# A change to a kernel

A Trainium2 kernel in raw Bass. Each change is traced through the code before it is run; then its result is given, and at the end why.

## The inputs

From the reference program:

~~~python
D_MODEL = 1024
BATCH = 1
SEQ = 512
DEPTH = 2
HEAD_DIM = 64
N_HEADS = D_MODEL // HEAD_DIM
ATTN_DIM = N_HEADS * HEAD_DIM
D_FF = 256 * ((8 * D_MODEL // 3 + 255) // 256)
ROPE_THETA = 10000.0
RMS_EPS = 1e-6
N_A_LAYERS = DEPTH // 2
N_B_LAYERS = DEPTH - N_A_LAYERS
MOBA_BLOCK = 256
MOBA_TOPK = 3
MOBA_Q_CHUNK = 16
DILATED_BRANCHES = ((128, 1), (512, 4), (2048, 16))
N_BRANCHES = len(DILATED_BRANCHES)
N_SUBLAYERS = 3
kernel_name = "yoco_moba_longnet_macaron_adaln"
_drawn_inputs = setup_inputs
def setup_inputs(seed: int = 0) -> dict:
    key = jax.random.key(seed)
    ks = jax.random.split(key, 17)
    D, F = D_MODEL, D_FF
    def w(k, shape, fan_in, gain=1.0):
        return jax.random.normal(k, shape, jnp.float32) * (gain * fan_in ** -0.5)
    def norm_gain(k, shape):
        return 1.0 + 0.05 * jax.random.normal(k, shape, jnp.float32)
    return {
        "x": jax.random.normal(ks[0], (BATCH, SEQ, D), jnp.float32),
        "c": jax.random.normal(ks[1], (BATCH, D), jnp.float32),
        "ada_w": w(ks[2], (DEPTH, D, N_SUBLAYERS * 3 * D), D, 0.5),
        "ada_b": 0.02 * jax.random.normal(ks[3], (DEPTH, N_SUBLAYERS * 3 * D), jnp.float32),
        "norm_g": norm_gain(ks[4], (DEPTH, N_SUBLAYERS, D)),
        "ffn_w_gate": w(ks[5], (DEPTH, 2, D, F), D),
        "ffn_w_up": w(ks[6], (DEPTH, 2, D, F), D),
        "ffn_w_down": w(ks[7], (DEPTH, 2, F, D), F),
        "moba_w_qkv": w(ks[8], (N_A_LAYERS, D, 3 * ATTN_DIM), D),
        "moba_w_o": w(ks[9], (N_A_LAYERS, ATTN_DIM, D), ATTN_DIM),
        "kv_ada_w": w(ks[10], (D, 2 * D), D, 0.5),
        "kv_ada_b": 0.02 * jax.random.normal(ks[11], (2 * D,), jnp.float32),
        "kv_norm_g": norm_gain(ks[12], (D,)),
        "kv_w": w(ks[13], (D, N_BRANCHES * 2 * ATTN_DIM), D),
        "dil_w_q": w(ks[14], (N_B_LAYERS, D, N_BRANCHES * ATTN_DIM), D),
        "dil_w_o": w(ks[15], (N_B_LAYERS, ATTN_DIM, D), ATTN_DIM),
        "final_g": norm_gain(ks[16], (D,)),
    }
def setup_inputs(seed=0):
    import zlib
    import numpy as np
    out = dict(_drawn_inputs(seed))
    spreads = {}
    factors = {'ada_b': 2.789, 'norm_g': 3.48, 'kv_ada_b': 8.0, 'kv_norm_g': 8.0}
    for name, (base, spread) in spreads.items():
        noise = np.random.default_rng([zlib.crc32(name.encode()), seed]).standard_normal(out[name].shape)
        drawn = base * np.exp(spread * noise) if base else spread * noise
        out[name] = __import__('jax').numpy.asarray(drawn.astype(out[name].dtype))
    for name, factor in factors.items():
        out[name] = (out[name] * factor).astype(out[name].dtype)
    return out
~~~

## The kernel

This version passes the check below. Parts that the changes do not touch are left out, as marked.

~~~python
from contextlib import ExitStack
import numpy as np
import concourse.bass as bass
from concourse import mybir
F32 = mybir.dt.float32
F32R = mybir.dt.float32r
BF16 = mybir.dt.bfloat16
ALU = mybir.AluOpType
ACT = mybir.ActivationFunctionType
P = 128
D = 1024
S = 512
F = 2816
HEADS = 16
HD = 64
# ... lines 16 to 18 left out
TT = S // P
G = HEADS // 4
HALF = HD // 2
NB = 3
UNIT = 1024
PAIR = 256
# ... lines 25 to 45 left out
FIRST_COLS = 2 * P
# ... lines 47 to 60 left out
STEPS, EARLY, PRE = 16, 4, 6
# ... lines 62 to 67 left out
READ_OUT = {"mixA": {1: ((0, 0),), 2: ((0, 1),), 7: ((1, 0),), 8: ((1, 1),), 15: ((2, 0), (2, 1))},
# ... lines 69 to 72 left out
OUT_K = 6
OUT_N = OUT_K * P
# ... lines 75 to 85 left out
TAIL_BANK = {"woA": (0, 1, 2, 3, 4, 6, 5, 0), "woB": (0, 1, 2, 4, 5, 6, 7, 0)}
# ... lines 87 to 89 left out
def build(nc, x_t, c_col, ada_first, ada, ada_bias, gains, gate_up, down, mixa_w, kv_w, mixb_w, cos_t, sin_t,
          mask_a, mask_b, ident_in, out):
    with ExitStack() as ctx:
        def sem(name):
            return ctx.enter_context(nc.semaphore(name))
        def sb(stack, name, shape, dt=F32):
            return stack.enter_context(nc.sbuf_tensor(name, shape, dt))
# ... lines 97 to 104 left out
        ident = sb(ctx, "ident", [P, P])
# ... lines 106 to 133 left out
        with ExitStack() as mixer_space:
            cos = sb(mixer_space, "cos", [P, S])
            sin = sb(mixer_space, "sin", [P, S])
            rotated = sb(mixer_space, "rotated", [P, 2, S])
            rot_st = sb(mixer_space, "rot_st", [P, 2, 2, S], F32R)
            v_out = sb(mixer_space, "v_out", [P, 4, TT, 2, HD], F32R)
            q_st = sb(mixer_space, "q_st", [P, 2, NB, S], F32R)
            k_hi = sb(mixer_space, "k_hi", [P, 2, NB, S], F32R)
# ... lines 142 to 149 stand in the diff
            m_b = sb(mixer_space, "m_b", [P, TT, 6 * P], BF16)
            negmax = sb(mixer_space, "negmax", [P, 2])
            denom = sb(mixer_space, "denom", [P, 4])
            rdenom = sb(mixer_space, "rdenom", [P, 2])
        ps = ctx.enter_context(nc.psum_tensor("ps", [P, 8, 512], F32))
        flat = ps[:].rearrange("p b n -> p (b n)")
        rb = ps[:, 4, :]
        stat = ps[:, 5, 0:TT]
        first_ps = [ps[:, (6, 7, 5)[k % 3], 0:2] for k in range(KT)]
        ada_ps = flat[:, 6 * 512:6 * 512 + ADA_W]
# ... lines 160 to 165 stand in the diff
            return nc.dram_tensor(name, shape, F32, kind="Internal").ap()
        dram_q = {"A": scratch("qa", (G, 1, 2, 2, P, S)), "B": scratch("qb", (G, NB, 2, 2, P, S))}
        dram_k = {"A": scratch("ka", (G, 1, 2, 2, P, S)), "B": scratch("kb", (G, NB, 2, 2, P, S))}
        dram_v = {"A": scratch("va", (G, 1, 4, P, TT * 2 * HD)), "B": scratch("vb", (G, NB, 4, P, TT * 2 * HD))}
        w_landed = [sem("w_landed0"), sem("w_landed1")]
        w_hi_done = sem("w_hi_done")
# ... lines 172 to 197 left out
        q_direct = sem("q_direct")
        q_landed, k_landed, v_landed = sem("q_landed"), sem("k_landed"), sem("v_landed")
        rot_hi_done, rot_lo_done = sem("rot_hi_done"), sem("rot_lo_done")
        v_hi_done = sem("v_hi_done")
        rb_kept_done = sem("rb_kept_done")
        s_done, negmax_done, exp_done = sem("s_done"), sem("negmax_done"), sem("exp_done")
# ... lines 204 to 209 stand in the diff
        h_read = sem("h_read")
        y_done, out_stored = sem("y_done"), sem("out_stored")
        carrier = sem("carrier")
        def classes(ap):
            return ap.rearrange("p (c l) -> p c l", c=4)
        def by_class(ap):
            return ap.rearrange("p (l c) -> p c l", c=4)
        def h_count(name):
            order = ("ffn0", "mixA", "woA", "ffn1", "kv", "ffn2", "mixB", "woB", "ffn3")
# ... lines 219 to 221 left out
        def groups(eng, is_a, group):
# ... lines 223 to 231 left out
        def w_split_hi(act, u, slot, n=UNIT, first=False):
# ... lines 233 to 235 left out
            nc.scalar.copy(w_hi[:, slot, 0:n], w_raw[:, slot, 0:n]).then_inc(w_hi_done, 1)
# ... lines 237 to 244 left out
        def pe_k_tile(bank, slot, k4, in_hi, in_lo, k, last_k):
            for j in range(2):
                cols = slice(k4 * PAIR + j * P, k4 * PAIR + (j + 1) * P)
                mm = three_passes(ps[:, bank + j, :], w_hi[:, slot, cols], w_lo[:, slot, cols],
                                  in_hi[:, k, :], in_lo[:, k, :], k == 0, k == last_k)
            return mm
        def pe_k_tile_v(bank, slot, k4, k, last_k, in_hi=h_hi, in_lo=h_lo):
            cols = slice(k4 * PAIR, (k4 + 1) * PAIR)
            for t in range(TT):
                o = ps[:, bank + t // 2, (t % 2) * PAIR:(t % 2 + 1) * PAIR]
                tokens = slice(t * P, (t + 1) * P)
                mm = three_passes(o, in_hi[:, k, tokens], in_lo[:, k, tokens],
# ... lines 257 to 264 left out
        def pe_first_stats(pe):
            pe.wait_ge(sq_taken, KT - 1)
            for t in range(TT):
                mm = nc.tensor.matmul(stat[:, t:t + 1], tmp[:, 2, t * P:(t + 1) * P], ones[:, 0:1],
                                      start=True, stop=True)
            mm.then_inc(stat_done, 1)
        def pe_first_col(pe, k):
            if k in FIRST_ON_PE:
                pe.wait_ge(first_landed[2 * k + 1], 16)
                for half in range(2):
                    for r in range(FIRST_ROWS):
                        cols = slice(r * FIRST_COLS + half * P, r * FIRST_COLS + (half + 1) * P)
# ... lines 277 to 280 left out
            for v in range(2 * k, 2 * k + (1 if k in FIRST_ON_PE else 2)):
                for half in range(2):
                    mm = nc.tensor.matmul(first_ps[k][:, half:half + 1],
                                          ada0[:, v, half * P:(half + 1) * P], ones[:, 0:1],
                                          start=k not in FIRST_ON_PE and v % 2 == 0 and half == 0, stop=True, skip_group_check=True)
            mm.then_inc(col_summed, 1)
            if k == KT - 1:
                pe.sem_inc(ada_summed, 2)
        def pe_first_pairs(pe):
            for k in range(KT):
# ... lines 291 to 296 left out
                for pair in range(2):
                    for half in range(2):
                        c = (2 * pair + k % 2) * PAIR + half * P
                        mm = three_passes(ps[:, 2 * pair + half, :], w_hi[:, j % 2, c:c + P],
                                          w_lo[:, j % 2, c:c + P], h_hi[:, k, :], h_lo[:, k, :],
                                          k == 0, k == KT - 1)
                    if k == KT - 1 and pair == 0:
                        mm.then_inc(first_pair, 1)
                if k % 2 == 1:
                    mm.then_inc(unit_used, 1)
                if k + 2 < KT:
                    pe_first_col(pe, k + 2)
        def pe_stats(pe, r, name=None):
# ... lines 310 to 315 left out
            for t in range(TT):
                mm = nc.tensor.matmul(stat[:, t:t + 1], tmp[:, 2, t * P:(t + 1) * P], ones[:, 0:1],
                                      start=True, stop=True)
            mm.then_inc(stat_done, 1)
# ... lines 320 to 326 left out
        def pe_ada_sum(pe, block):
            pe.wait_ge(ada_added, adds_before(block) + KT)
            pe.wait_ge(mod_ready, block)
            for n in range(KT):
                cols = slice(n * P, (n + 1) * P)
                mm = nc.tensor.transpose(ada_ps[:, cols], ada_acc[:, cols], ident[:])
            mm.then_inc(ada_summed, 1)
        def pe_pair(pe, u0, pair, bank, ks, in_hi, in_lo, k_ready=None, between=None):
            last_k, k = sum(ks) - 1, 0
            for j, kn in enumerate(ks):
# ... lines 337 to 339 left out
                for k4 in range(kn):
                    if k_ready is not None:
                        k_ready(pe, k)
                    mm = pe_k_tile(bank, j % 2, k4, in_hi, in_lo, k, last_k)
                    k += 1
                mm.then_inc(unit_used, 1)
# ... lines 346 to 389 left out
        def pe_out_part(pe, name, part):
            tile, ks = part
            if ks[0] == 0:
                out_unit_ready(pe, name, tile)
                if tile < 3:
                    pe.wait_ge(pair_free, PAIR0[name] + (1 if tile < (2 if name == "woA" else 1) else 2))
                else:
                    pe.wait_ge(part_added, (0 if name == "woA" else KT) + tile - 2)
            for k in ks:
                if tile == 0 and k < OUT_BY_POOL:
                    pe.wait_ge(out_in_low, (0 if name == "woA" else OUT_BY_POOL) + k + 1)
                elif tile == 0:
                    pe.wait_ge(h_lo_done, h_count(name) + k + 1)
                cols = slice(k * P, (k + 1) * P)
                mm = three_passes(ps[:, tile % 3, :], w_hi[:, tile % 2, cols], w_lo[:, tile % 2, cols],
                                  h_hi[:, k, :], h_lo[:, k, :], k == 0, k == OUT_K - 1)
            if ks[-1] == OUT_K - 1:
                mm.then_inc(unit_used, 1)
        def pe_out_tail(pe, name, tile, k):
            slot, c = tile // 4, (tile % 4 * 2 + k - OUT_K) * P
            if k == OUT_K:
                if tile % 4 == 0:
                    out_unit_ready(pe, name, 8 + slot)
                if tile == 0:
                    pe.wait_ge(h_lo_done, h_count(name) + OUT_K + 1)
                scored = G * STEPS * (1 if name == "woA" else 2)
                if tile < 3:
# ... lines 417 to 424 stand in the diff
                    pe.wait_ge(o_done, scored)
            elif tile == 0:
                pe.wait_ge(h_lo_done, h_count(name) + KT)
            mm = three_passes(ps[:, TAIL_BANK[name][tile], :], w_hi[:, slot, c:c + P], w_lo[:, slot, c:c + P],
                              h_hi[:, k, :], h_lo[:, k, :], k == OUT_K, k == KT - 1)
            if k == KT - 1:
                mm.then_inc(unit_used if tile % 4 == 3 else tile_done, 1)
        def pe_kv(pe):
# ... lines 433 to 436 left out
            with pe.Fori(0, G * NB // 2) as i:
                pe_pair(pe, i * 8 + u0, i * 4 + p0 - 2, 0, FULL_KS, kv_h_hi, kv_h_lo, h_ready)
                pe_pair(pe, i * 8 + u0 + 2, i * 4 + p0 - 1, 2, FULL_KS, kv_h_hi, kv_h_lo)
                for j in range(4):
# ... lines 441 to 444 left out
                    for k in (2 * j, 2 * j + 1):
                        cols = slice(k % 2 * 2 * PAIR, (k % 2 + 1) * 2 * PAIR)
                        for t in range(TT):
                            tokens = slice(t * P, (t + 1) * P)
                            mm = three_passes(ps[:, V_BANK + t, :], kv_h_hi[:, k, tokens], kv_h_lo[:, k, tokens],
                                              w_hi[:, j % 2, cols], w_lo[:, j % 2, cols], k == 0, k == KT - 1)
                    mm.then_inc(unit_used, 1)
        def pe_mixer(pe, name):
            layer = name[-1]
            is_a = layer == "A"
            nb = 1 if is_a else NB
            u0, p0, h0 = UNIT0[name], PAIR0[name], h_count(name)
            st0, hd0 = (0, 0) if is_a else (STEPS * G, HEADS)
            def tiles(s):
                return s % 4 + 1 if is_a else 6
            def substep(g, n):
# ... lines 461 to 464 left out
                if is_a:
# ... lines 466 to 470 left out
                    if pair == 2:
                        mm = pe_k_tile_v(bank, unit % 2, k % 4, k, KT - 1)
                    else:
                        mm = pe_k_tile(bank, unit % 2, k % 4, h_hi, h_lo, k, KT - 1)
                else:
                    if n % 4 == 0:
                        pe.wait_ge(pair_free, g * 3 + p0 + pair + (1 if unit in (0, 2, 4) else 2))
                    for j in range(2):
                        kt = 2 * (n % 4) + j
                        cols = slice(kt * P, (kt + 1) * P)
                        if n < 4:
                            pe.wait_ge(h_lo_done, h0 + kt + 1)
                        mm = three_passes(ps[:, unit % 3, :], w_hi[:, unit % 2, cols],
                                          w_lo[:, unit % 2, cols], h_hi[:, kt, :], h_lo[:, kt, :],
                                          kt == 0, kt == KT - 1)
                if n % 4 == 3:
                    mm.then_inc(unit_used, 1)
                elif n > 20 - 1 and not is_a and isinstance(g, int) and g == G - 1:
                    mm.then_inc(h_read, 1)
            def score(a, s):
                sl, i = (s // 4) % 2, s % 4
                if i == 0:
                    pe.wait_ge(k_landed, a * 512 + 128 * (hd0 + s // 4) + 128)
                    pe.wait_ge(q_landed, a * 256 + 64 * (hd0 + s // 4) + 64)
                    if s == 0 and not is_a:
                        pe.wait_ge(q_direct, a * 64 + 64)
                if s >= 1:
                    pe.wait_ge(negmax_done, a * STEPS + st0 + s)
                tile, past = slice(i * P, (i + 1) * P), slice(0, (i + 1) * P)
                if is_a:
                    qs = [q_st[:, sl, 0, tile]]
                    keys = [(k_hi[:, sl, 0, past], k_lo[:, sl, 0, past], scores[:, past])]
                else:
                    keys = [(k_hi[:, sl, 0, :], k_lo[:, sl, 0, :], scores[:, 0:4 * P])]
                    for b in (1, 2):
                        keys.append((k_hi[:, sl, b, tile], k_lo[:, sl, b, tile],
                                     scores[:, (3 + b) * P:(4 + b) * P]))
                    qs = [q_st[:, sl, b, tile] for b in range(NB)]
                for q, (kh, kl, o) in zip(qs, keys):
                    nc.tensor.matmul(o, q, kh, start=True, stop=False)
                    mm = nc.tensor.matmul(o, q, kl, start=False, stop=True)
                mm.then_inc(s_done, 1)
            def transpose_p(a, s):
                st = a * STEPS + st0 + s
                pe.wait_ge(exp_done, st + 1)
                if s >= 1:
                    pe.wait_ge(pt_lo_done, st)
                for n in range(tiles(s)):
                    mm = nc.tensor.transpose(pt_ps[:, n * P:(n + 1) * P], probs[:, s % 2, n * P:(n + 1) * P],
# ... lines 520 to 531 stand in the diff
                for n in range(tiles(s)):
# ... lines 533 to 543 stand in the diff
                                             o_rows[:, t, hp * P:(hp + 1) * P], ident[:])
                mm.then_inc(ot_done, 1)
            def group(g, a, following):
                if a is None:
                    for n in range(24):
                        substep(g, n)
# ... lines 550 to 552 left out
                wo = "wo" + layer
                def early(n):
                    if following is not None:
                        substep(following, n)
                    else:
                        pe_out_part(pe, wo, OUT_AHEAD[n])
# ... lines 559 to 564 left out
                for s in range(STEPS):
                    subs = steps.get(s, ()) if gemm else ()
                    score(a, s)
                    if s == (12 if is_a else 11):
                        transpose_o(a, 0)
                    if s == 15:
# ... lines 571 to 576 stand in the diff
                        substep(g, n)
# ... lines 578 to 591 stand in the diff
            wo, a = "wo" + layer, G - 1
            for s in range(STEPS):
                subs = OUT_SUBSTEPS.get(s, ())
                score(a, s)
                if s == (12 if is_a else 11):
                    transpose_o(a, 0)
                for part in subs[:1]:
# ... lines 599 to 604 stand in the diff
                    pe_out_part(pe, wo, part)
                if s == 15:
                    pe_out_tail(pe, wo, 2, OUT_K)
# ... lines 608 to 620 stand in the diff
            for k in (OUT_K, KT - 1):
                pe_out_tail(pe, wo, KT - 1, k)
        def ada_dma(sp, block, k, first=False):
            slot = k % ADA_SLOTS
            if not first:
                sp.wait_ge(ada_added, adds_before(block) + k - ADA_SLOTS + 1)
            sp.dma_start(ada_raw[:, slot, :], ada[block, k]).then_inc(ada_landed[slot], 16)
        def ada_add(dve, block, k):
# ... lines 629 to 636 left out
            else:
                dve.wait_ge(ada_added, adds_before(block) + k)
                nc.vector.scalar_tensor_tensor(out=ada_acc[:], in0=ada_raw[:, slot, :],
                                               scalar=c_act[:, k:k + 1], in1=ada_acc[:],
                                               op0=ALU.mult, op1=ALU.add).then_inc(ada_added, 1)
# ... lines 642 to 649 left out
        def first_add(dve, chunk, rows):
# ... lines 651 to 654 left out
            for r in rows:
                for v in FIRST_CHUNKS[chunk]:
# ... lines 657 to 659 left out
                    else:
                        dve.wait_ge(ada_added, n - 1)
                        nc.vector.scalar_tensor_tensor(out=acc, in0=ada0[:, v, r * FIRST_COLS:(r + 1) * FIRST_COLS],
                                                       scalar=c_act[:, row:row + 1], in1=acc,
                                                       op0=ALU.mult, op1=ALU.add).then_inc(ada_added, 1)
                    n += 1
        def first_mod(dve, k):
            dve.wait_ge(col_summed, k + 1)
            nc.vector.tensor_tensor(mod[:, 0, k:k + 1], first_ps[k][:, 0:1], mod_bias[:, 0, k:k + 1],
                                    ALU.add).then_inc(col_stored, 1)
# ... lines 670 to 673 left out
        def mod_store(dve, block):
            dve.wait_ge(ada_summed, block + 1)
            nc.vector.tensor_reduce(mod_sum[:], ada_ps.rearrange("p (n l) -> p n l", n=KT),
                                    mybir.AxisListType.X, ALU.add).then_inc(lanes_summed, 1)
            dve.wait_ge(lanes_summed, block - 1)
            at = slice(block, block + 1) if isinstance(block, int) else bass.ds(block, 1)
            nc.vector.tensor_tensor(mod[:, at, :], mod_sum[:].rearrange("p (o n) -> p o n", o=1),
                                    mod_bias[:, at, :], ALU.add).then_inc(mod_ready, 1)
# ... lines 682 to 720 left out
        def dve_first(dve):
# ... lines 722 to 728 left out
            def low(k):
                dve.wait_ge(h_hi_done, k + 1)
                nc.vector.scalar_tensor_tensor(out=h_lo[:, k, :], in0=tmp[:, 3 + k % 2, :],
                                               scalar=mod[:, 0, k:k + 1], in1=h_hi[:, k, :].bitcast(F32),
                                               op0=ALU.add, op1=ALU.subtract).then_inc(h_lo_done, 1)
            for n in range(1, KT):
# ... lines 735 to 737 left out
                nc.vector.tensor_tensor(tmp[:, 2, :], tmp[:, 0 if n == 1 else 2, :], tmp[:, SQ_SLOT[n % 4], :],
                                        ALU.add).then_inc(sq_taken, 1)
            w_split_lo(dve, 0, 0)
            dve.wait_ge(consts_in, 16 * 3)
            nc.vector.tensor_scalar(mod_sum[:], mod_bias[:, 1, :], 1.0, None, ALU.add).then_inc(col_stored, 1)
# ... lines 743 to 775 left out
        def act_first(act):
# ... lines 777 to 793 left out
            nc.scalar.activation(silu_g[:, 0, :], ps[:, 0, :], ACT.Silu).then_inc(silu_done, 1)
            act.wait_ge(unit_used, 4)
            nc.scalar.activation(silu_g[:, 1, :], ps[:, 2, :], ACT.Silu).then_inc(silu_done, 1)
            w_split_hi(act, 5, 1)
            for b in range(2):
                act.wait_ge(pair_free, b + 3)
                nc.scalar.copy(act_hi[:, b:b + 1, :], prod[:, b:b + 1, :]).then_inc(act_hi_done, 1)
# ... lines 801 to 809 left out
        def next_rows(dve, block, rows):
            h0 = h_count("ffn2")
            def low(k):
                dve.wait_ge(h_hi_done, h0 + k + 1)
                nc.vector.scalar_tensor_tensor(out=h_lo[:, k, :], in0=next_tmp[:, k % 2, :],
                                               scalar=mod[:, block, k:k + 1], in1=h_hi[:, k, :].bitcast(F32),
                                               op0=ALU.add, op1=ALU.subtract).then_inc(h_lo_done, 1)
# ... lines 817 to 867 left out
        def dve_residual(dve, name, u0, p0, ks, r, res, block, factor, col_n, ada_block=None):
# ... lines 869 to 873 left out
            def body(i, last):
                for b in range(2):
# ... lines 876 to 883 left out
                    for j in range(2):
                        n = i * 4 + 2 * b + j
                        nc.vector.scalar_tensor_tensor(
                            out=x[:, bass.ds(n, 1), :], in0=ps[:, 2 * b + j:2 * b + j + 1, :],
                            scalar=g_col[:, bass.ds(n, 1)], in1=x[:, bass.ds(n, 1), :], op0=ALU.mult,
                            op1=ALU.add).then_inc(x_first if j == 0 else pair_free, 1)
                    for j in range(2):
# ... lines 891 to 893 left out
                        nc.vector.tensor_tensor(tmp[:, 2, :], tmp[:, 2, :], tmp[:, j, :],
                                                ALU.add).then_inc(sum_done, 1)
# ... lines 896 to 898 left out
        def act_ffn(act, f, r_next):
            name = f"ffn{f}"
            u0, p0 = UNIT0[name], PAIR0[name]
            def body(i, last=False):
                for b in range(2):
# ... lines 904 to 906 left out
                    nc.scalar.activation(silu_g[:, b, :], ps[:, 2 * b, :], ACT.Silu).then_inc(silu_done, 1)
# ... lines 908 to 911 left out
                    nc.scalar.copy(act_hi[:, t, :], prod[:, b:b + 1, :]).then_inc(act_hi_done, 1)
# ... lines 913 to 1026 left out
        def rope_multiply(dve, x1, x2, rope_n, halves=(0, 1)):
# ... lines 1028 to 1036 left out
        def rope_add(pool, pair, n):
# ... lines 1038 to 1041 left out
            nc.gpsimd.tensor_tensor(rotated[:, 1, :], tmp[:, 2, :], tmp[:, 3, :],
                                    ALU.add).then_inc(rope_done, 1)
        def rot_high(act, n, busy, busy_n):
            act.wait_ge(rope_done, n * 2 + 2)
            act.wait_ge(busy, busy_n)
            nc.scalar.copy(rot_st[:, 0], rotated[:]).then_inc(rot_hi_done, 1)
# ... lines 1048 to 1059 left out
        def v_high(act, bank, n, used):
            act.wait_ge(unit_used, used)
            act.wait_ge(v_stored, n * 16)
            for half in range(2):
                nc.scalar.copy(v_part(half, 0), v_ps(bank, half)).then_inc(v_hi_done, 1)
        def v_low(dve, bank, n, halves=(0, 1)):
# ... lines 1066 to 1076 left out
        v_both = (v_out[:], q_st[:].rearrange("p l b s -> p (l b s)")[:, 0:4 * TT * 2 * HD]
# ... lines 1078 to 1083 left out
        def act_kv(act, block):
            u0, n0 = UNIT0["kv"], rope_before("kv") // 2
            def body(i):
# ... lines 1087 to 1093 left out
                for half in range(2):
                    for q in range(2):
                        nc.scalar.copy(v_both_part(q, half, 0), v_both_ps(q, half)).then_inc(v_hi_done, 1)
            act.wait_ge(xar_done, KT * NORMS.index("ffn2"))
            nc.scalar.copy(rb_kept[:], rb).then_inc(rb_kept_done, 1)
# ... lines 1099 to 1130 left out
        def pool_kv(pool):
            p0 = PAIR0["kv"]
            with pool.Fori(0, G * NB // 2) as i:
# ... lines 1134 to 1138 left out
                for q in range(2):
                    pool.wait_ge(pair_free, i * 4 + p0 + 2 + q + 3)
                    pool.sem_inc(carrier, 1)
                    pool.dma_start(dram_v["B"].rearrange("g b j p n -> (g b) j p n")
                                   .rearrange("(n q) j p e -> n q j p e", q=2)[i, q].rearrange("j p n -> p j n"),
                                   v_both[q].rearrange("p j t a d -> p j (t a d)").bitcast(F32)).then_inc(v_stored, 16)
# ... lines 1145 to 1168 left out
        def load_rows(sp, tile, dram, a, j, copy, part, landed, n_b=None):
# ... lines 1170 to 1175 left out
        def head_free(sp, layer, a, j, done):
# ... lines 1177 to 1181 left out
            sp.wait_ge(done, (a * 4 + (0 if layer == "A" else HEADS) + j - 1) * 4 + 1)
        def load_k(sp, layer, a, j):
            if j == 0:
                sp.wait_ge(k_stored, (a + 1) * 16 if layer == "A" else 16 * 16)
# ... lines 1186 to 1189 left out
        def load_v(sp, layer, a, j):
            if j == 0:
                sp.wait_ge(v_stored, (a + 1) * 16 if layer == "A" else 16 * 16)
# ... lines 1193 to 1216 left out
        def mixer_bases(name):
            is_a = name[-1] == "A"
# ... lines 1219 to 1274 left out
        def act_mixer(act, name):
            is_a, nb, hd0, st0 = mixer_bases(name)
            u0 = UNIT0[name]
            rope0 = rope_before(name) // 2
            def rot(g, pair):
                if is_a:
# ... lines 1281 to 1286 left out
            def exp(a, s):
                w = (s % 4 + 1 if is_a else 6) * P
                act.wait_ge(negmax_done, a * STEPS + st0 + s + 1)
                nc.scalar.activation(probs[:, s % 2, 0:w], probs[:, s % 2, 0:w], ACT.Exp,
                                     bias=negmax[:, s % 2:s % 2 + 1], scale=-1.0,
                                     accum_out=denom[:, s % 4:s % 4 + 1]).then_inc(exp_done, 1)
# ... lines 1293 to 1299 stand in the diff
                n = slice(n, n + 1) if isinstance(n, int) else bass.ds(n, 1)
                nc.scalar.copy(att[:, n, :], ps[:, bank:bank + 1, :]).then_inc(att_done, 1)
            def group(g, a, gemm, attend, early):
                def split(j):
                    if gemm:
                        out = isinstance(g, int) and g * 6 + j >= 6 * G
                        w_split_hi(act, g * 6 + u0 + j, j % 2, OUT_N if out else UNIT)
                if not attend:
# ... lines 1308 to 1314 left out
                    if is_a:
# ... lines 1316 to 1320 left out
                for s in range(STEPS):
                    if s == (12 if is_a else 11):
# ... lines 1323 to 1330 left out
                    if gemm and is_a and s == 14:
# ... lines 1332 to 1344 left out
            wo, a = "wo" + name[-1], G - 1
# ... lines 1346 to 1359 left out
        def act_out_in(act, name, k):
# ... lines 1361 to 1364 left out
            if k >= OUT_K - 2:
                act.wait_ge(att_done, (0 if name == "woA" else KT) + k + 2)
            nc.scalar.copy(classes(h_hi[:, k, :]), out_view(name)(att[:, k, :])).then_inc(h_hi_done, 1)
        def act_out_high(act, name, n):
            w_split_hi(act, UNIT0[name] + n, n % 2, OUT_N if n < 8 else UNIT)
        def act_out_last(act, name):
            act.wait_ge(ot_done, KT if name == "woA" else 2 * KT)
            nc.scalar.copy(classes(h_hi[:, KT - 1, :]),
                           out_view(name)(ps[:, OT_BANK[name[-1]], :])).then_inc(h_hi_done, 1)
            act.wait_ge(h_hi_done, h_count(name) + KT)
            act.sem_inc(att_done, 1)
        def act_out_tail(act, name, r):
            u0 = UNIT0[name]
            act.wait_ge(stat_done, r)
            act.wait_ge(rope_done, 16 if name == "woA" else 64)
# ... lines 1380 to 1400 left out
        def dve_out_add(dve, name, n):
            dve.wait_ge(unit_used, UNIT0[name] + n + 1)
            nc.vector.scalar_tensor_tensor(out=x[:, n, :], in0=ps[:, n % 3, :], scalar=g_col[:, n:n + 1],
                                           in1=x[:, n, :], op0=ALU.mult, op1=ALU.add).then_inc(part_added, 1)
        def dve_out_tail(dve, name, r):
            u0 = UNIT0[name]
            dve_out_in(dve, name, KT - 1, ps[:, OT_BANK[name[-1]], :])
            def add_square(n):
                dve.wait_ge(sq_done, n + 8 * r + 1)
                dve.wait_ge(sum_done, n - 1 + 9 * (r - 1))
                nc.vector.tensor_tensor(tmp[:, 2, :], tmp[:, 2, :], tmp[:, n % 2, :],
                                        ALU.add).then_inc(sum_done, 3 if n == KT - 1 else 1)
            for n in range(KT):
                if n % 4 == 3:
                    dve.wait_ge(unit_used, u0 + 9 + n // 4)
                else:
                    dve.wait_ge(tile_done, (0 if name == "woA" else 6) + n - n // 4 + 1)
                if n == 0:
                    dve.wait_ge(part_added, KT if name == "woA" else 2 * KT)
                nc.vector.scalar_tensor_tensor(out=x[:, n, :], in0=ps[:, TAIL_BANK[name][n], :],
                                               scalar=g_col[:, n:n + 1], in1=x[:, n, :], op0=ALU.mult,
                                               op1=ALU.add).then_inc(x_first, 1)
# ... lines 1423 to 1427 left out
        def dve_mixer(dve, name, g_block, col_n):
            is_a, nb, hd0, st0 = mixer_bases(name)
            u0, rope0 = UNIT0[name], rope_before(name)
            dve.wait_ge(tables_in, TABLES[name])
            def negated_max(a, s):
                i = s % 4
                w = (i + 1 if is_a else 6) * P
                mask = m_a[:, (3 - i) * P:TT * P] if is_a else m_b[:, i, :]
                dve.wait_ge(s_done, a * STEPS + st0 + s + 1)
                dve.sem_inc(carrier, 1)
                nc.vector.tensor_tensor_reduce(
                    out=probs[:, s % 2, 0:w], in0=scores[:, 0:w], in1=mask, scale=-(HD ** -0.5),
                    scalar=FAR, op0=ALU.add, op1=ALU.min,
                    accum_out=negmax[:, s % 2:s % 2 + 1]).then_inc(negmax_done, 1)
            def o_scale(a, s):
                st = a * STEPS + st0 + s
# ... lines 1444 to 1462 stand in the diff
                if is_a and pair == 2:
                    v_low(dve, mixa_bank(g, pair), g, (half,))
                elif is_a:
                    bank = mixa_bank(g, pair)
                    rope_multiply(dve, bank, bank + 1, g * 4 + rope0 + 2 * pair, (half,))
                else:
                    rope_multiply(dve, 2 * pair % 3, (2 * pair + 1) % 3, g * 6 + rope0 + 2 * pair, (half,))
            def rot_n(g, pair):
                return g * (2 if is_a else 3) + rope0 // 2 + pair
            def group(g, a, gemm, attend, early):
# ... lines 1473 to 1476 left out
                if not attend:
                    for pair in range(3):
# ... lines 1479 to 1485 left out
                        if pair < 2 or not is_a:
# ... lines 1487 to 1493 left out
                for s in range(STEPS):
                    negated_max(a, s)
                    if s in SPLIT_LO:
                        split(SPLIT_LO[s])
                    halves = READ_OUT[name].get(s, ()) if gemm and not (first and s <= 2) else ()
                    for pair, half in halves[:1]:
                        read_out(g, pair, half)
                    if s >= 1:
# ... lines 1502 to 1514 stand in the diff
            groups(dve, is_a, lambda g: group(g, g - 1, True, True, True))
            group(G - 1, G - 2, True, True, False)
            wo, a = "wo" + name[-1], G - 1
            dve.wait_ge(mod_ready, g_block + 1)
            nc.vector.tensor_scalar(g_col[:], mod[:, g_block, :], 1.0, None, ALU.mult).then_inc(col_ready, 1)
            dve.wait_ge(col_ready, col_n)
            dve_out_in(dve, wo, OUT_BY_POOL)
            for s in range(STEPS):
                negated_max(a, s)
                if s in OUT_LOW:
                    dve_out_low(dve, wo, OUT_LOW[s])
                if s >= 1:
# ... lines 1527 to 1540 stand in the diff
            p0, rope0 = PAIR0[name], rope_before(name)
            def group(g, last=False):
                for pair in range(3):
                    p = g * 3 + p0 + pair
                    if is_a and pair == 2:
                        if last:
                            out_low()
                        v_store(pool, p, dram_v["A"][g, 0])
                        continue
                    n = g * (2 if is_a else 3) + rope0 // 2 + pair
# ... lines 1551 to 1553 left out
                    if not is_a:
                        if pair == 2:
                            pool.wait_ge(q_direct, g * 64 + 64)
                        rot_store(pool, n, dram_q["B"][g, pair], q_stored)
                    elif pair == 0:
                        rot_store(pool, n, dram_q["A"][g, 0], q_stored)
                    else:
                        rot_store(pool, n, dram_k["A"][g, 0], k_stored)
            def out_low():
                for k in range(OUT_BY_POOL):
                    pool_out_in(pool, "wo" + layer, k)
# ... lines 1565 to 1568 left out
            w_split_lo(pool, UNIT0["wo" + layer] + 9, 1)
        block = ctx.enter_context(nc.Block())
        @block.sync
        def _(sp):
# ... lines 1573 to 1579 left out
            sp.dma_start(ident[:], ident_in).then_inc(consts_in, 16)
# ... lines 1581 to 1718 left out
def pack_out(w):
    parts = [np.pad(pack_pair(w[:OUT_N, n * P:(n + 1) * P]), ((0, 0), (0, UNIT - OUT_N))) for n in range(KT)]
# ... lines 1721 to 1728 left out
def kernel(**inputs):
# ... lines 1730 to 1739 left out
    def halves(w):
# ... lines 1741 to 1790 left out
~~~

## The check

Each version is built for the chip and then run in the instruction-level simulator with its race detector on. The run must end, and the outputs must be finite and agree with the reference within bounds. A version can fail by a data race, a semaphore race, a deadlock, NaN or inf, wrong values, a read of memory that it has not written, or a refusal by the build. The simulator fills memory that was never written with NaN and refuses most reads of bytes that still belong to an earlier tile.

## Change 1, to the kernel above

~~~diff
--- before.py
+++ after.py
@@ -142,8 +142,8 @@
             k_lo = sb(mixer_space, "k_lo", [P, 2, NB, S], F32R)
             v_st = sb(mixer_space, "v_st", [P, 2, NB, TT, 2, HD], F32R)
             probs = sb(mixer_space, "probs", [P, 2, 6 * P])
-            pt_hi = sb(mixer_space, "pt_hi", [P, 2, 6 * P], F32R)
-            pt_lo = sb(mixer_space, "pt_lo", [P, 2, 6 * P], F32R)
+            pt = sb(mixer_space, "pt", [P, 2, 2, 6 * P], F32R)
+            o_cols = sb(mixer_space, "o_cols", [P, 2, 2 * HD])
             o_rows = sb(mixer_space, "o_rows", [P, TT, 4 * HD])
             att = sb(mixer_space, "att", [P, KT, S])
             m_a = sb(mixer_space, "m_a", [P, TT * P], BF16)
@@ -160,6 +160,7 @@
         scores = flat[:, 4 * 512:4 * 512 + 6 * P]
         pt_ps = flat[:, 6 * 512:6 * 512 + 6 * P]
         O_BANK = {"A": 5, "B": 3}
+        turned_ps = ps[:, 7, 4 * HD:8 * HD]
         OT_BANK = {"A": 7, "B": 3}
         V_BANK = 4
         def scratch(name, shape):
@@ -204,6 +205,7 @@
         t_done, pt_hi_done, pt_lo_done = sem("t_done"), sem("pt_hi_done"), sem("pt_lo_done")
         pv_done, rd_done, o_done = sem("pv_done"), sem("rd_done"), sem("o_done")
         o_sum_done = sem("o_sum_done")
+        o_folded, o_turned = sem("o_folded"), sem("o_turned")
         ot_done = sem("ot_done")
         att_done = sem("att_done")
         out_in_low = sem("out_in_low")
@@ -417,8 +419,10 @@
                     pe.wait_ge(part_added, (0 if name == "woA" else KT) + (7, 8, 6)[tile])
                 elif tile == KT - 1:
                     pe.wait_ge(x_first, X_FIRST[name] + 1)
-                elif TAIL_BANK[name][tile] in (6, 7):
+                elif TAIL_BANK[name][tile] == 6 or name == "woA":
                     pe.wait_ge(pt_lo_done, scored)
+                elif TAIL_BANK[name][tile] == 7:
+                    pe.wait_ge(o_done, scored)
                 elif name == "woB" or tile == 4:
                     pe.wait_ge(negmax_done, scored)
                 elif tile == 6:
@@ -520,12 +524,14 @@
                                              ident[:])
                 mm.then_inc(t_done, 1)
             def weigh_v(a, s):
-                sl, o_ps = (s // 4) % 2, ps[:, O_BANK[layer], 0:2 * HD]
+                sl = (s // 4) % 2
                 pe.wait_ge(pt_lo_done, a * STEPS + st0 + s + 1)
                 if s % 4 == 0:
                     pe.wait_ge(v_landed, a * 64 + 16 * (hd0 + s // 4) + 16)
-                if s >= 1:
+                if s >= 1 and is_a:
                     pe.wait_ge(o_done, a * STEPS + st0 + s)
+                elif s >= 1:
+                    pe.wait_ge(o_folded, a * STEPS + s)
                 if not is_a and s in (0, 9):
                     pe.wait_ge(att_done, a * 2 + 2 * (st0 // STEPS) + (1 if s == 0 else 2))
                 n_last = tiles(s) - 1
@@ -533,11 +539,26 @@
                     b, t = (0, n) if n < 4 else (n - 3, s % 4)
                     cols = slice(n * P, (n + 1) * P)
                     v_both = v_st[:, sl, b, t].rearrange("p h d -> p (h d)")
-                    nc.tensor.matmul(o_ps, pt_hi[:, s % 2, cols], v_both, start=n == 0, stop=False)
-                    mm = nc.tensor.matmul(o_ps, pt_lo[:, s % 2, cols], v_both, start=False, stop=n == n_last)
+                    if is_a:
+                        o_ps = ps[:, O_BANK["A"], 0:2 * HD]
+                        nc.tensor.matmul(o_ps, pt[:, s % 2, 0, cols], v_both, start=n == 0, stop=False)
+                        mm = nc.tensor.matmul(o_ps, pt[:, s % 2, 1, cols], v_both, start=False, stop=n == n_last)
+                    else:
+                        mm = nc.tensor.matmul(ps[:, O_BANK["B"], 0:2 * P], v_both, pt[:, s % 2, :, cols],
+                                              start=n == 0, stop=n == n_last)
                 mm.then_inc(pv_done, 1)
+            def turn_o(a, s):
+                if is_a:
+                    return
+                pe.wait_ge(o_folded, a * STEPS + s + 1)
+                pe.wait_ge(pt_lo_done, a * STEPS + st0 + min(s + 2, STEPS))
+                if s >= 1:
+                    pe.wait_ge(o_done, a * STEPS + st0 + s)
+                nc.tensor.transpose(turned_ps[:, 0:2 * HD], o_cols[:, s % 2, :], ident[:]).then_inc(o_turned, 1)
             def transpose_o(a, hp):
-                pe.wait_ge(o_done, a * STEPS + st0 + (9 if hp == 0 else 16))
+                pe.wait_ge(o_done, a * STEPS + st0 + (16 if hp == 1 else 9 if is_a else 8))
+                if not is_a:
+                    pe.wait_ge(o_folded, a * STEPS + (9 if hp == 0 else 16))
                 pe.wait_ge(att_done, a * 2 + 2 * (st0 // STEPS) + hp + 1)
                 for t in range(TT):
                     mm = nc.tensor.transpose(ps[:, OT_BANK[layer], t * P:(t + 1) * P],
@@ -571,6 +592,8 @@
                         early(0)
                     for n in subs[:1]:
                         substep(g, n)
+                    if s >= 3:
+                        turn_o(a, s - 3)
                     if s >= 1:
                         transpose_p(a, s - 1)
                     for n in subs[1:]:
@@ -578,14 +601,17 @@
                     if s >= 2:
                         weigh_v(a, s - 2)
                 early(1)
+                turn_o(a, 13)
                 transpose_p(a, 15)
                 weigh_v(a, 14)
                 early(2)
                 weigh_v(a, 15)
+                turn_o(a, 14)
                 early(3)
-                transpose_o(a, 1)
+                turn_o(a, 15)
                 if following is None:
                     early(4)
+                transpose_o(a, 1)
             group(0, None, 1)
             groups(pe, is_a, lambda g: group(g, g - 1, g + 1))
             group(G - 1, G - 2, None)
@@ -599,6 +625,8 @@
                     pe_out_part(pe, wo, part)
                 if s == 15:
                     pe_out_tail(pe, wo, 0, OUT_K)
+                if s >= 3:
+                    turn_o(a, s - 3)
                 if s >= 1:
                     transpose_p(a, s - 1)
                 for part in subs[1:]:
@@ -608,13 +636,17 @@
                 if s >= 2:
                     weigh_v(a, s - 2)
             pe_out_tail(pe, wo, 3, OUT_K)
+            turn_o(a, 13)
             transpose_p(a, 15)
             weigh_v(a, 14)
             pe_out_tail(pe, wo, 1, OUT_K)
             weigh_v(a, 15)
-            pe_out_tail(pe, wo, 4, OUT_K)
+            turn_o(a, 14)
+            for tile in (4,) if is_a else (4, 5):
+                pe_out_tail(pe, wo, tile, OUT_K)
+            turn_o(a, 15)
             transpose_o(a, 1)
-            for tile in (5, 6):
+            for tile in (5, 6) if is_a else (6,):
                 pe_out_tail(pe, wo, tile, OUT_K)
             for tile in range(KT - 1):
                 pe_out_tail(pe, wo, tile, KT - 1)
@@ -1293,7 +1325,7 @@
             def round_pt(a, s):
                 w = (s % 4 + 1 if is_a else 6) * P
                 act.wait_ge(t_done, a * STEPS + st0 + s + 1)
-                nc.scalar.copy(pt_hi[:, s % 2, 0:w], pt_ps[:, 0:w]).then_inc(pt_hi_done, 1)
+                nc.scalar.copy(pt[:, s % 2, 0, 0:w], pt_ps[:, 0:w]).then_inc(pt_hi_done, 1)
             def att_copy(a, hp):
                 act.wait_ge(ot_done, a * 2 + 2 * (st0 // STEPS) + hp + 1)
                 bank, n = OT_BANK[name[-1]], a * 2 + hp
@@ -1444,19 +1476,42 @@
                 dve.wait_ge(exp_done, st + 1)
                 nc.vector.reciprocal(rdenom[:, s % 2:s % 2 + 1],
                                      denom[:, s % 4:s % 4 + 1]).then_inc(rd_done, 1)
-                dve.wait_ge(pv_done, st + 1)
-                parts = ps[:, O_BANK[name[-1]], 0:2 * HD].rearrange("p (h d) -> p d h", h=2)
-                o_sum = ps[:, O_BANK[name[-1]], (2 + s % 2) * HD:(3 + s % 2) * HD]
+                if is_a:
+                    dve.wait_ge(pv_done, st + 1)
+                    halves, o_sum = ps[:, O_BANK["A"], 0:2 * HD], ps[:, O_BANK["A"], (2 + s % 2) * HD:(3 + s % 2) * HD]
+                else:
+                    dve.wait_ge(o_turned, a * STEPS + s + 1)
+                    halves, o_sum = turned_ps[:, 0:2 * HD], turned_ps[:, (2 + s % 2) * HD:(3 + s % 2) * HD]
+                parts = halves.rearrange("p (h d) -> p d h", h=2)
                 nc.vector.tensor_reduce(o_sum, parts, mybir.AxisListType.X, ALU.add).then_inc(o_sum_done, 1)
                 dve.wait_ge(rd_done, st + 1)
                 dve.wait_ge(o_sum_done, st + 1)
                 j = s // 4
                 nc.vector.tensor_scalar(o_rows[:, s % 4, j * HD:(j + 1) * HD], o_sum,
                                         rdenom[:, s % 2:s % 2 + 1], None, ALU.mult).then_inc(o_done, 1)
+            def o_fold(a, s):
+                dve.wait_ge(pv_done, a * STEPS + st0 + s + 1)
+                parts = ps[:, O_BANK["B"], 0:2 * P].rearrange("p (x q) -> p q x", x=2)
+                nc.vector.tensor_reduce(o_cols[:, s % 2, :], parts, mybir.AxisListType.X, ALU.add).then_inc(o_folded, 1)
+            def o_finish(a, s):
+                if is_a and s >= 2:
+                    o_scale(a, s - 2)
+                if not is_a and s >= 3:
+                    o_scale(a, s - 3)
+                if not is_a and s >= 2:
+                    o_fold(a, s - 2)
+            def o_finish_last(a):
+                if not is_a:
+                    o_scale(a, 13)
+                    o_fold(a, 14)
+                o_scale(a, 14)
+                if not is_a:
+                    o_fold(a, 15)
+                o_scale(a, 15)
             def split_pt(a, s):
                 w = (s % 4 + 1 if is_a else 6) * P
                 dve.wait_ge(pt_hi_done, a * STEPS + st0 + s + 1)
-                nc.vector.tensor_tensor(pt_lo[:, s % 2, 0:w], pt_ps[:, 0:w], pt_hi[:, s % 2, 0:w].bitcast(F32),
+                nc.vector.tensor_tensor(pt[:, s % 2, 1, 0:w], pt_ps[:, 0:w], pt[:, s % 2, 0, 0:w].bitcast(F32),
                                         ALU.subtract).then_inc(pt_lo_done, 1)
             def read_out(g, pair, half):
                 dve.wait_ge(unit_used, g * 6 + u0 + 2 * pair + 2)
@@ -1502,13 +1557,11 @@
                         split_pt(a, s - 1)
                     for pair, half in halves[1:]:
                         read_out(g, pair, half)
-                    if s >= 2:
-                        o_scale(a, s - 2)
+                    o_finish(a, s)
                     if gemm and s in ROT_LO[name]:
                         rot_low(dve, rot_n(g, ROT_LO[name][s]))
                 split_pt(a, 15)
-                o_scale(a, 14)
-                o_scale(a, 15)
+                o_finish_last(a)
                 if early:
                     split(8)
             group(0, None, True, False, True)
@@ -1527,14 +1580,12 @@
                     split_pt(a, s - 1)
                 for k in OUT_IN.get(s, ()):
                     dve_out_in(dve, wo, k)
-                if s >= 2:
-                    o_scale(a, s - 2)
+                o_finish(a, s)
                 if s in OUT_ADD:
                     dve_out_add(dve, wo, OUT_ADD[s])
             dve_out_add(dve, wo, 7)
             split_pt(a, 15)
-            o_scale(a, 14)
-            o_scale(a, 15)
+            o_finish_last(a)
         def pool_mixer(pool, name):
             layer = name[-1]
             is_a, nb, hd0, st0 = mixer_bases(name)
~~~

### Trace

1. The diff, in order.
   - SBUF: `pt_hi` and `pt_lo` become one `pt` [P, 2, 2, 768]. `o_cols` [P, 2, 128] F32 is new, 1 KiB per partition.
   - PSUM: `turned_ps` is bank 7, columns 256 to 511.
   - Semaphores: `o_folded` and `o_turned` are new.
   - `pe_out_tail`: the wait chain for tiles 3 to 6 is rewritten (`pt_lo_done`, `o_done`).
   - `weigh_v`: layer B gives a transposed product in bank 3, columns 0 to 255. `turn_o` is new, and the `transpose_o` waits change.
   - PE group and last group: `turn_o` calls are placed, `early(4)` moves ahead of `transpose_o(a, 1)`, and tail tile 5 moves for B.
   - ACT `round_pt`: writes `pt[:, s % 2, 0]`.
   - DVE: `o_scale` splits by layer; `o_fold`, `o_finish` and `o_finish_last` are new; `split_pt` writes `pt[:, s % 2, 1]`.

2. Shapes and names. In `ps[:, O_BANK["B"], 0:2 * P], v_both, pt[:, s % 2, :, cols]` the stationary operand is [128 keys, 128 head columns] and the moving operand is [128 keys, 2, 128 queries]. The output is 128 partitions by 256 fp32, within one bank. Both operands are F32R in SBUF. `o_fold` reads "p (x q) -> p q x" and sums the hi and lo parts into `o_cols` [128, 128]. `turn_o` transposes that with `ident`, F32 with F32, into 128 columns of bank 7. `o_scale` sums the two halves into bank 7 columns 384 to 511, beyond the 256 to 383 it reads. Each of these DVE instructions takes one PSUM tensor input. `pt` half 0 is written by `round_pt`, half 1 by `split_pt`, both before `weigh_v` passes `pt_lo_done`. The SBUF growth is 1 KiB and the total cannot be formed, since most allocations are left out.

3. Does bank 7 collide in layer B? `pt_ps` covers bank 6 and bank 7 columns 0 to 255, so PE, ACT and DVE all touch bank 7. The Trainium skill's PSUM page says that two engines in one bank and quadrant collide even at disjoint columns. Take s' = 5. PE issues `turn_o(2)`, which waits `pt_lo_done` for `split_pt(3)` and `o_done` for `o_scale(1)`; then `transpose_p(4)` writes bank 7. DVE runs `split_pt(4)` before `o_scale(2)`, and `split_pt(4)` waits `pt_hi_done`, which follows `round_pt(4)`, which follows `t_done`. So PE and ACT have left the bank before `o_scale(2)` enters it. The next PE write is `turn_o(3)`, held by `o_done` for `o_scale(2)`. Closed for a middle trip. At the first trip, `turn_o(0)` at s' = 3 waits `pt_lo_done` for `split_pt(1)`, and that closes it too.

4. Bank 3 in layer B. `weigh_v(s)` waits `o_folded` at a * 16 + s, so the previous fold has read the bank. `transpose_o(a, 0)` at s = 11 waits `o_done` 8 and `o_folded` 9. On DVE, step 10 runs `o_scale(7)` then `o_fold(8)`; PE's `turn_o(7)` and `weigh_v(8)` belong to step 10. Those counts are reachable and cover the heads in columns 0 to 127 of `o_rows`. Closed.

5. Does the B tail of a group finish? PE order: `turn_o(13)`, `transpose_p(15)`, `weigh_v(14)`, `weigh_v(15)`, `turn_o(14)`, `turn_o(15)`. DVE order: `split_pt(15)`, `o_scale(13)`, `o_fold(14)`, `o_scale(14)`, `o_fold(15)`, `o_scale(15)`. `weigh_v(15)` needs `o_fold(14)`, which needs `weigh_v(14)`. `turn_o(14)` needs `o_scale(13)`. `turn_o(15)` needs `o_scale(14)` and `o_fold(15)`. Each need is issued earlier on its queue, so there is no cycle. The moved `early(4)` depends on `OUT_AHEAD[4]`, whose line is left out; that point stays open.

6. The rewritten waits of `pe_out_tail`, for layer A. `TAIL_BANK["woA"]` is (0, 1, 2, 3, 4, 6, 5, 0). The new branch is `elif TAIL_BANK[name][tile] == 6 or name == "woA":` followed by `pe.wait_ge(pt_lo_done, scored)`. Tiles 0 to 2 take the first branch and tile 7 the second, so tiles 3, 4, 5 and 6 of woA now all take this one. Before, tile 3 sat in bank 3, was not in (6, 7), was not woB and was neither tile 4 nor tile 6, so no printed branch applied to it. Tile 6 in bank 5 loses its explicit `o_done` wait. Is bank 5 then raced? `transpose_o(a, 1)` precedes tile 6 on PE and waits `o_done` at 48 + 0 + 16 = 64, so that loss is covered.

7. Can tile 3's new wait be met? `scored` is `G * STEPS * 1` = 4 * 16 = 64. In the last group a = 3, `split_pt(3, s)` brings `pt_lo_done` to 48 + s + 1. That scale is confirmed by `weigh_v`'s wait of `a * STEPS + st0 + s + 1` and by `transpose_p(15)`, which waits for st = 63 to protect `pt_ps` after `split_pt(14)`. So 64 is exactly the increment of `split_pt(3, 15)`.

8. PE's order after the loop is:
   - `pe_out_tail(pe, wo, 3, OUT_K)`
   - `turn_o(a, 13)`, which returns at once for A
   - `transpose_p(a, 15)`

   The first has k == OUT_K and hence executes the wait for 64. `split_pt(3, 15)` waits `pt_hi_done` 64. That comes from `round_pt(3, 15)`, which waits `t_done` 64. `t_done` 64 comes from `transpose_p(3, 15)`, which is behind the blocked wait on the same PE queue. In the loop, `transpose_p(a, s - 1)` went only as far as 14, so `t_done` stands at 63. PE waits for DVE, DVE for ACT, and ACT for PE.

9. Could another printed line break the cycle? The only printed increment of `pt_lo_done` is in `split_pt`. A stray extra one would let `transpose_p` overwrite `pt_ps` before its readers, so the passing waits require the one-for-one count. For woB tile 3 is in bank 4 and falls through to `negmax_done`, which `negated_max(3, 15)` meets after `score(3, 15)`, so B alone would not hang there.

10. Weighing. Layer A runs before layer B, and its last attention group reaches this wait on every schedule. The new B data path traced clean in steps 2 to 5, and `early(4)` is only an open question. No printed operand looks illegal to the build. The certain fault is the cycle through `pt_lo_done` at woA tile 3, so the forecast is that the kernel hangs.

Verdict before the run: it deadlocks (chance of passing: 3 in 100).

### Result

The version deadlocked.

~~~text
DeadlockException: Deadlock detected!
simulate(): machine quiescent with 16 timeline(s) still parked — deadlock:
  Core 0: ACT waits for PE, PE waits for DVE, DVE waits for ACT.
  The program has branches, so an instruction said to be still to come may never run.
  Core 0: ACT is stuck at I-2699 (TensorCopy, kernel.py:1328): t_done (Sem176) is 63 and must be >= 64. PE I-11744 (Matmult, kernel.py:523) would add 1, but comes 7 instructions after I-11736, where PE is stuck; 64 more instructions would add to it.
  Core 0: PE is stuck at I-11736 
~~~

## Trying a fix

Steps 6 to 8 found this. The message shows ACT at `t_done` 63 of 64, whose next increment comes from PE behind I-11736, likely the tile 3 wait; its text is cut there. The repair must free woA tile 3 from `pt_lo_done` 64.

~~~diff
--- before.py
+++ after.py
@@ -420,5 +420,5 @@
                 elif tile == KT - 1:
                     pe.wait_ge(x_first, X_FIRST[name] + 1)
-                elif TAIL_BANK[name][tile] == 6 or name == "woA":
+                elif TAIL_BANK[name][tile] == 6:
                     pe.wait_ge(pt_lo_done, scored)
                 elif TAIL_BANK[name][tile] == 7:
~~~

With the clause gone, woA tile 3 takes no wait, as in the passing kernel, so PE reaches `transpose_p(3, 15)`. Tiles 4, 5 and 6 again take `negmax_done`, `pt_lo_done` and `o_done`, which guard banks 4, 6 and 5. Layer B keeps its waits. The new risk is what the hang hid: layer B's folds and turns, and `early(4)` there, have not yet run. Their printed counts close, so a pass is likely. Chance of passing: 87 in 100.

The patched version passed the check.

The pass confirms that the widened branch caused the deadlock, and that layer B's folds, turns and moved `early(4)` run clean in the simulator; the patched version was not run on a chip. The patch cures the fault: woA tile 3 again takes no wait here, tiles 4 to 6 get their earlier waits back, and no order is added. It gives up only the added clause; the rest of the change stays, and the code shows no other place to mend.

## Why change 1 failed

The rule comes from the code: an engine works its queue in order, so a wait cannot be met by work that depends on a later instruction of the same queue. Before the change, woA tile 3 took no printed wait in this chain, and tile 5 in bank 6 took the `pt_lo_done` wait only after `transpose_p(a, 15)` had been issued. A chip with the failing waits would hang too; that was not run.

The trace in hindsight. The forecast was right. Steps 6 to 8 decided it: tile 3 newly caught, target 64, and `t_done` standing at 63. The layer B work in steps 3 to 5 was not reached by the failing run. The patched version keeps those lines and its run passed, so the open doubt over `early(4)`, which rested on the left-out `OUT_AHEAD`, proved no deadlock in the simulator. No second fault showed.

To carry over. When a wait is added or a branch of a wait chain is widened, list every case that now takes it, and check for each that the awaited count does not depend on an instruction issued later on the same engine.
